# A change to a kernel

A Trainium2 kernel in raw Bass. Each change is traced through the code before it is run; then its result is given, and at the end why.

## The inputs

From the reference program:

~~~python
D_MODEL = 1024
BATCH = 1
SEQ = 256
DEPTH = 1
DEC_BATCH = 8
DEC_SEQ = 1
PAST_LEN = 2048
PAGE_SIZE = 128
MLA_HEADS = 8
Q_LORA = 256
KV_LORA = 128
QK_NOPE = 128
QK_ROPE = 64
V_HEAD = 128
ROPE_THETA = 10000.0
ATTN_SCALE = (QK_NOPE + QK_ROPE) ** -0.5
Q_BLOCK = 128
GLA_HEADS = 4
GLA_DK = 128
GLA_DV = 256
GLA_RANK = 16
GLA_TAU = 16.0
GLA_CHUNK = 64
N_MEM = 256
MEM_HEADS = 4
MEM_HEAD_DIM = 128
N_EXPERTS = 32
TOP_K = 4
D_FF = 1024
SWIGLU_LIMIT = 7.0
SWIGLU_ALPHA = 1.702
EPS = 1e-6
MLA_V_WIDTH = MLA_HEADS * V_HEAD
GLA_K_WIDTH = GLA_HEADS * GLA_DK
GLA_V_WIDTH = GLA_HEADS * GLA_DV
MEM_WIDTH = MEM_HEADS * MEM_HEAD_DIM
IN_SPLITS = (Q_LORA, KV_LORA, QK_ROPE, GLA_K_WIDTH, GLA_K_WIDTH, GLA_V_WIDTH, GLA_V_WIDTH, GLA_RANK, D_MODEL, D_MODEL)
D_IN = Q_LORA + KV_LORA + QK_ROPE + 2 * GLA_K_WIDTH + 2 * GLA_V_WIDTH + GLA_RANK + 2 * D_MODEL
kernel_name = "hybrid_mla_gla_moe_decode_step"
~~~

The reference program's inputs, by name, type and shape:

~~~text
x_prompt: float32 [1, 256, 1024]
x_sample: float32 [8, 1, 1024]
cache_kv_latent: float32 [1, 160, 128, 128]
cache_k_rope: float32 [1, 160, 128, 64]
state_gla: float32 [1, 8, 4, 128, 256]
cache_mem_k: float32 [1, 8, 256, 4, 128]
cache_mem_v: float32 [1, 8, 256, 4, 128]
page_table: int32 [8, 16]
mem_prompt: float32 [1, 256, 1024]
g_attn: float32 [1, 1024]
w_in: float32 [1, 1024, 5584]
g_q: float32 [1, 256]
g_kv: float32 [1, 128]
w_uq: float32 [1, 256, 1536]
w_uk: float32 [1, 128, 8, 128]
w_uv: float32 [1, 128, 8, 128]
w_a2: float32 [1, 16, 512]
b_a: float32 [1, 512]
g_gla: float32 [1, 256]
w_o_mla: float32 [1, 1024, 1024]
w_o_gla: float32 [1, 1024, 1024]
w_out: float32 [1, 1024, 1024]
g_mem: float32 [1, 1024]
w_mk: float32 [1, 1024, 512]
w_mv: float32 [1, 1024, 512]
g_cross: float32 [1, 1024]
w_mq: float32 [1, 1024, 512]
w_mo: float32 [1, 512, 1024]
g_ffn: float32 [1, 1024]
w_router: float32 [1, 1024, 32]
b_router: float32 [1, 32]
w_gate_up: float32 [1, 32, 1024, 2048]
b_gate_up: float32 [1, 32, 2048]
w_down: float32 [1, 32, 1024, 1024]
b_down: float32 [1, 32, 1024]
g_final: float32 [1024]
~~~

## The kernel

This version passes the check below. Parts that the changes do not touch are left out, as marked.

~~~python
from contextlib import ExitStack
import numpy as np
import concourse.bass as bass
from concourse import mybir
ALU = mybir.AluOpType
ACT = mybir.ActivationFunctionType
F32 = mybir.dt.float32
I32 = mybir.dt.int32
U32 = mybir.dt.uint32
AX = mybir.AxisListType.X
P = 128
D = 1024
KC = D // P
PROMPT, SAMPLE = 256, 8
T = PROMPT + SAMPLE
TILES = [(0, 128), (128, 128), (256, 8)]
H_MLA, NOPE, ROPE, LORA = 8, 128, 64, 128
H_GLA, DK, DV, CH = 4, 128, 256, 64
NCH = PROMPT // CH
# ... lines 20 to 32 left out
GAINS = {"g_attn": 0, "g_mem": 8, "g_cross": 16, "g_ffn": 24, "g_final": 32, "g_q": 40, "g_kv": 42, "g_gla": 43, "b_a": 45}
N_GAINS = 49
CONSTS = {}
for _name, _n in [("ident", 128), ("ones", 128), ("count", 64), ("before", 128), ("rot", 128), ("cos", T), ("sin", T),
# ... lines 37 to 39 left out
N_CONST = sum(n for _, n in CONSTS.values())
KEPT = CONSTS["before"][0] + CONSTS["before"][1]
A_NORMED, A_TABLE = 19840, 19840 + KC * T
A_SMALL = A_TABLE + N_CONST - KEPT
MOE_END = 13352
ARENA = MOE_END + 3 * SLOT
assert A_SMALL + 1280 <= ARENA
def constants():
# ... lines 48 to 53 left out
    put("ident", np.eye(P, dtype=f))
# ... lines 55 to 63 left out
    pos = np.concatenate([np.arange(PROMPT), np.full(SAMPLE, PAST)]).astype(f)
# ... lines 65 to 84 left out
EARLY = [f"gv{c}" for c in range(4)] + [f"gq{h}" for h in range(4)] + [f"gk{h}" for h in range(4)] + [f"gv{c}" for c in range(4, 8)]
AT_UNIT = {1: ["pv0"], 2: ["pv1"], 3: ["ol0", "pv2"], 5: ["pv3"], 6: ["ol1"], 7: [f"uv{h}" for h in range(7)]}
TURN_AT_UNIT = {5: ["ks"], 7: [f"v{n}" for n in range(6)]}
LIN = (["cq0", "cq1", "ckv", "kr", "rotk", "mk0"]
       + [f"qn{h}" for h in range(8)] + [f"qr{j}" for j in range(4)] + [f"rot{j}" for j in range(4)]
       + [f"ql{h}" for h in range(8)] + ["qb", "mk1", "own0", "own1", "rep0", "rep1", "mk2", "mk3", "mv0", "mv1"]
# ... lines 91 to 97 stand in the diff
       + [f"mq{h}" for h in range(4)] + ["xs", "xh0", "xh1", "xh2", "xpv0", "xpv1", "xh3", "xpick"]
       + [f"mo{c}" for c in range(8)] + ["lg", "lt0", "lt1", "lt2", "rk"])
LI = {n: i for i, n in enumerate(LIN)}
NORM_CHUNKS = {3: 2, 4: 1, 1: 1}
BY_CHUNK = (5, 6)
TURN = (["gains0", "gains1", "uk0", "uk1"] + [f"m{c}" for c in range(8)]
# ... lines 104 to 109 left out
RING = [("in_a", "kr"), ("uq", "qr3"), ("mk", "mk3"), ("mv", "mv1"), ("gv0", "gv3"), ("gq", "gq3"), ("gk", "gk3"), ("gv1", "gv7"),
        ("uv", "uv7"), ("gg0", "gg3"), ("gg1", "gg7"), ("zm0", "zm3"), ("zm1", "zm7"), ("zg0", "zg3"), ("zg1", "zg7"),
# ... lines 112 to 120 left out
def build(nc, ins, outs, consts, gains):
# ... lines 122 to 126 left out
    with ctx:
        sems = {}
        def S(name):
            if name not in sems:
                sems[name] = ctx.enter_context(nc.semaphore("s_" + name))
            return sems[name]
        def sb(name, n, dt=F32, p=P):
            return ctx.enter_context(nc.sbuf_tensor(name, [p, n], dt))
        B = [ctx.enter_context(nc.psum_tensor(f"bank{i}", [P, 512], F32)) for i in range(8)]
        TURN_BANKS, SCORE_BANK = [B[5], B[6]], B[7]
        SCORE_BANKS = [B[7], B[4]]
# ... lines 138 to 142 left out
        A = sb("arena", ARENA)
        normed = A[:, A_NORMED:A_NORMED + KC * T]
        table = A[:, A_TABLE:A_TABLE + N_CONST - KEPT]
# ... lines 146 to 149 left out
        ident, ones = con("ident"), con("ones")
        def slot(n):
            if n < RING_SLOTS:
                return ring[:, n * SLOT:(n + 1) * SLOT]
            o = {6: MOE_END, 7: 0, 8: MOE_END + SLOT, 9: MOE_END + 2 * SLOT}[n]
            return A[:, o:o + SLOT]
        def view(o, n, b=None):
            v = A[:, o:o + n]
            return v if b is None else v.rearrange("p (a b) -> p a b", b=b)
        X = ring[:, 4 * SLOT:6 * SLOT]
# ... lines 160 to 163 left out
        n_T = normed.rearrange("p (c t) -> p c t", t=T)
        memk = view(0, 1024, NMEM)
        memv = view(1024, 1024, 512)
        squares = view(2048, 2112)
        big2, big3, big4, big5 = (view(4160 + 2112 * i, 2112, T) for i in range(4))
        o = [12608]
        def small(n, b=None):
            v = view(o[0], n, b)
            o[0] += n
            return v
        cq, ckvT, krT, rotk = small(2 * T, T), small(T), small(T), small(T)
# ... lines 175 to 180 left out
        KTl = [view(15408, 1024), view(16432, 1024), view(2048, 1024), view(3072, 1024)]
        KTr = [view(17456, 512), view(17968, 512), view(10496, 512), view(11008, 512)]
        ukT = view(7328, 1024)
        mk_tok = [view(7328 + 512 * i, 512) for i in range(2)]
        own_lat, own_rope = (view(18480 + 256 * i, 256).rearrange("p (b k) -> p b k", k=32) for i in range(2))
        copies = view(1024, 512)
        own_rows = view(19248, 256, 128)
        pages = view(19504, 24)
        idx = A[:, 19528:19544].bitcast(U32).rearrange("p (i b) -> p i b", i=2)
        past = slot(3).rearrange("p (g n) -> p g n", g=2)
        q_blocks = past[:, 1, :].rearrange("p (g n) -> p g n", g=2)[:, :, 0:768].rearrange("p g (c j k) -> p g c j k", c=6, j=4)
        PAST_BANKS = [B[4], B[5], B[6], B[7]]
        exps = view(19728, 4)
        w_r, w_ga, w_a2_sb = view(A_SMALL, 256), view(A_SMALL + 256, 128), A[0:16, A_SMALL + 384:A_SMALL + 896]
        ga = A[0:16, 18816:18816 + T]
        b_r = sb("b_router_sb", NE, p=1)
        def lin_bank(name):
            return B[LI[name] % 4]
# ... lines 199 to 204 left out
        def lin_done(eng, name):
            eng.wait_ge(S("product_out"), LI[name] + 1)
# ... lines 207 to 213 left out
        def w_ready(eng, name):
            n = RI[name]
            eng.wait_ge(S(f"slot{RING_SLOT[n]}_loaded"), 16 * (len(before_in_slot(n)) + 1))
# ... lines 217 to 219 left out
        gain_rows = view(4160 + 512, 128)
        wuk = view(10496, 1024)
        X_BANK = [B[i] for i in (0, 1, 2, 3, 7, 4, 5, 6)]
        row_sums = view(14806, 5)
        square_junk = [view(a, 1024) for a in (8384, 9408, 16432, 17456, 11520)]
# ... lines 225 to 231 left out
        QUERY_BLOCKS = [(1, slice(0, 256)), (0, slice(256, 384))]
        gqT, gkT = view(15408, 1056, T), view(15408 + 1056, 1056, T)
        gla, gb = view(2048, 1056, T), view(2048 + 1056, 1056, T)
        gvT = big5
        q_pairs, q_turned = view(6272, 4 * T, T), view(11552, 4 * T, T)
        ge, gtmp = view(17520, 1056, T), xview(4096, 1056, T)
        states = view(2048, 4096).rearrange("p (h c v) -> p h c v", h=H_GLA, c=NCH)
        q_wide = view(18816, 1024).rearrange("p (h b k) -> p h b k", h=H_GLA, k=32)
        o_smp = xview(5152, 256)
        st_buf = [view(2048 + 1024 * i, 1024, DV) for i in range(4)]
# ... lines 242 to 249 stand in the diff
        gla_out = big4
        mla_out, sig_zm, sig_zg = xview(0, 2112, T), xview(2112, 2112, T), xview(4224, 2112, T)
        qx, xo = view(4160, 1056, T), view(4160 + 1056, 1056, T)
        Kx = view(11520, 8192).rearrange("p (b t n) -> p b t n", b=8, t=2)
        KxT = [view(10496 + 1024 * b, 1024, NMEM) for b in range(8)]
        Vx = [xview(1024 * b, 1024, 512) for b in range(8)]
        xq_wide = view(8384, 1024)
        xov = [view(9408 + 512 * i, 512) for i in range(2)]
        xatt = [view(6272 + 512 * i, 512, NMEM) for i in range(2)]
        xattT = [view(7296 + 512 * i, 512, PROMPT) for i in range(2)]
        xs, xsT = view(2048, 256), view(2304, 256, P)
        xshift, xsum, xinv = (view(2560 + 16 * i, 10) for i in range(3))
        hn_tok = view(4160, 3072, D)
        mo_ = [7232]
        def moe_buf(n, b=None):
            v = view(mo_[0], n, b)
# ... lines 266 to 291 left out
        y_tok = view(4160, 3072, D)
        g_rows, y_junk, y_mean = slot(8)[:, 0:D], slot(9)[:, 0:3072].rearrange("p (i n) -> p i n", n=512), slot(8)[:, D:D + 16]
        Y_BANK = [[B[0], B[1]], [B[2], B[3]], [B[4], B[7]]]
# ... lines 295 to 303 left out
        def _(sp):
            def into(n, nk, cols):
                return slot(n)[:, 0:nk * cols].rearrange("p (c n) -> p c n", c=nk)
# ... lines 307 to 311 left out
            for half in range(2):
                for name, w, at in (("gv", w_in, C_GV), ("gg", w_in, C_GG), ("zm", w_in, C_ZM), ("zg", w_in, C_ZG),
# ... lines 314 to 320 left out
            for n, (name, _) in enumerate(RING):
# ... lines 322 to 326 left out
                sp.dma_start(into(RING_SLOT[n], nk, cols), src).then_inc(S(f"slot{RING_SLOT[n]}_loaded"), 16)
# ... lines 328 to 331 left out
            def load_expert(n, rows, used=None):
                if used is not None:
                    sp.wait_ge(S(f"slot{n}_used"), used)
                sp.dma_start(slot(n).rearrange("p (c n) -> p c n", n=rows.shape[-1]), rows).then_inc(S(f"slot{n}_loaded"), 16)
# ... lines 336 to 343 left out
            def load_gate_up(e, odd, used):
                for j in range(4):
                    load_expert(GATE_UP_SLOT[j][odd], gate_up_of(e, j), used)
# ... lines 347 to 396 left out
            sp.wait_ge(S(f"slot{DOWN_SLOT[0]}_used"), npass * N_DOWN)
            r = GAINS["g_final"]
            sp.dma_start(g_rows, gains[r:r + KC, :].rearrange("(o c) p -> o (c p)", o=1).to_broadcast([P, D])).then_inc(S("g_rows"), 16)
            for tt, (t0, n) in enumerate(TILES):
                dst = y_prompt[0, t0:t0 + n, :] if tt < 2 else y_sample[:, 0, :]
                sp.wait_ge(S("y_rows_out"), tt + 1)
                sp.dma_start(dst, y_tok[0:n, tt, :]).then_inc(S("y_stored"), 16)
            sp.wait_ge(S("y_stored"), 48)
        @block.gpsimd
        def _(pool):
# ... lines 407 to 415 left out
            def store_state(b):
                pool.wait_ge(S("state_new"), b + 1)
                pool.dma_start(o_state_s[0, b].rearrange("h k v -> k h v"), st_buf[b % 4]).then_inc(S(f"state_out{b % 4}"), 16)
# ... lines 419 to 451 left out
            for b in range(8):
                if b == 2:
                    lin_full(pool, "uv7")
                if b >= 4:
                    pool.wait_ge(S(f"state_out{b % 4}"), 16)
# ... lines 457 to 463 left out
            pool.dma_start(o_state_p[0, 0].rearrange("h k v -> k h v"), states[:, :, NCH - 1, :]).then_inc(S("state_p_out"), 16)
# ... lines 465 to 477 left out
            for i in range(4):
                pool.wait_ge(S(f"state_out{i}"), 32)
        @block.tensor
        def _(pe):
# ... lines 482 to 517 left out
            def project(names, ring_name, nk, cols, rhs, width=T, m=P, first=0):
                w_ready(pe, ring_name)
                for j, name in enumerate(names):
                    a = first + m * j
                    open_bank(name)
                    for k in range(nk):
                        mm = nc.tensor.matmul(lin_bank(name)[0:m, 0:width], w(ring_name, nk, cols)[:, k, a:a + m], rhs[:, k, 0:width],
                                              start=(k == 0), stop=(k == nk - 1))
                    mm.then_inc(S("product_full"), 1)
# ... lines 527 to 618 left out
            def past_scores(q):
# ... lines 620 to 622 left out
                for c in range(6):
                    for j in range(4):
                        for a in range(4):
                            rows = slice(32 * a, 32 * a + 32)
                            if c < 4:
                                keys = KTl[j][rows, :].rearrange("p (t c k) -> p c t k", t=8, c=4)[:, c]
                            else:
                                keys = KTr[j][rows, :].rearrange("p (t c k) -> p c t k", t=8, c=2)[:, c - 4]
                            mm = nc.tensor.matmul(PAST_BANKS[a][32 * j:32 * j + 32, 0:256].rearrange("p (t k) -> p t k", t=8),
                                                  q_blocks[rows, q // 2, c, j, :], keys, start=(c == 0), stop=(c == 5))
                mm.then_inc(S("past_scores"), 1)
            def early(*numbers):
                for n in numbers:
                    if n < len(EARLY):
                        group, at = [("gv0", 0), ("gq", 4), ("gk", 8), ("gv1", 12)][n // 4]
                        project([EARLY[n]], group, 8, 512, n_T, first=128 * (n - at))
# ... lines 639 to 645 left out
            project(["mk2", "mk3"], "mk", 8, 512, memT, NMEM, first=2 * P)
# ... lines 647 to 667 left out
            lin("ga", [(w_ga[:, 16 * k:16 * k + 16], n_T[:, k, :]) for k in range(KC)], T, 16)
            early(1)
            lin_done(pe, "ga")
            for h in range(H_GLA):
                lin(f"la{h}", [(w_a2_sb[:, 128 * h:128 * h + 128], ga)], T)
            turn_probs(1)
            def turn_at_unit(u):
                if u == 5:
                    lin_done(pe, "gk3")
                    turn("ks", [(128 * h, gkT[:, h, PROMPT:T]) for h in range(H_GLA)])
# ... lines 678 to 687 left out
            def unit_scores(h):
# ... lines 689 to 692 left out
                half = slice(ROPE * (h % 2), ROPE * (h % 2) + ROPE)
                for qb, cols in QUERY_BLOCKS:
                    out, q0, kw = SCORE_BANKS[h % 2][:, cols], qb * P, (qb + 1) * P
                    nc.tensor.matmul(out, big4[:, h, q0:q0 + P], ckvT[:, 0:kw], start=True, stop=False)
# ... lines 697 to 720 left out
            def past_out(g):
                pe.wait_ge(S("o_past"), g + 1)
                lin(f"ol{g}", [(o_past[:, g, :], ident.rearrange("p (j k) -> p j k", k=32)[:, :, 0:8])], 32)
# ... lines 724 to 740 left out
            lin_done(pe, "att7")
            values_up(7)
            turned(pe, "ks")
            turned(pe, "v4")
            turned(pe, "v5")
            def outer_products(b):
# ... lines 747 to 755 stand in the diff
                for h in range(H_GLA):
                    mm = nc.tensor.matmul(SCORE_BANK[32 * h:32 * h + 32, 0:DV], q_wide[:, h, b, :], st_buf[b % 4][:, h, :],
                                          start=(b == 0), stop=(b == 7))
                mm.then_inc(S("state_read"), 1)
            pe.wait_ge(S("q_wide"), 1)
            for b in range(8):
                outer_products(b)
                if b < 6:
                    project([f"gg{b}"], f"gg{b // 4}", 8, 512, n_T, first=128 * (b % 4))
# ... lines 765 to 768 left out
            for tt in range(2):
                name = f"A{tt}"
                open_bank(name)
                for h in range(H_GLA):
                    for odd in range(2):
                        t0 = P * tt + CH * odd
                        mm = nc.tensor.matmul(lin_bank(name)[CH * odd:CH * odd + CH, CH * h:CH * h + CH], gkT[:, h, t0:t0 + CH],
                                              gqT[:, h, t0:t0 + CH], start=True, stop=True)
                mm.then_inc(S("product_full"), 1)
            pe.wait_ge(S("gla_kout"), 1)
            for tt in range(2):
                turn(f"ko{tt}", [(128 * h, gtmp[:, h, P * tt:P * tt + P]) for h in range(H_GLA)])
# ... lines 781 to 786 stand in the diff
                    for odd in range(2):
                        rows = slice(CH * odd, CH * odd + CH)
                        mm = nc.tensor.matmul(lin_bank(f"kv{2 * h + odd}")[:, DV * tt:DV * tt + DV], ko_tok[rows, tt, 128 * h:128 * h + 128],
# ... lines 790 to 796 stand in the diff
                mm = nc.tensor.matmul(lin_bank("spick")[:, 32 * j:32 * j + 32], o_smp[:, 128 * j:128 * j + 128],
                                      ident.rearrange("p (h k) -> p h k", k=32)[:, :, 0:8], start=True, stop=True)
            mm.then_inc(S("product_full"), 1)
            pe.wait_ge(S("gla_scores"), 1)
            pe.wait_ge(S("states_done"), 1)
            for tt in range(2):
                for pair in range(2):
                    name = f"go{2 * tt + pair}"
                    open_bank(name)
                    for h in (2 * pair, 2 * pair + 1):
                        at = DV * (h % 2)
                        for odd in range(2):
                            rows = slice(CH * odd, CH * odd + CH)
                            mm = nc.tensor.matmul(lin_bank(name)[rows, at:at + DV], AT[rows, tt, h, :], v_tok[rows, tt, DV * h:DV * h + DV],
                                                  start=True, stop=(tt + odd == 0))
                        for odd in range(2):
                            c = 2 * tt + odd
                            rows = slice(CH * odd, CH * odd + CH)
                            if c:
                                mm = nc.tensor.matmul(lin_bank(name)[rows, at:at + DV], gqT[:, h, CH * c:CH * c + CH], states[:, h, c - 1, :],
                                                      start=False, stop=True)
                    mm.then_inc(S("product_full"), 1)
            for name in ("zm", "zg"):
                for half in range(2):
                    project([f"{name}{c}" for c in range(4 * half, 4 * half + 4)], f"{name}{half}", 8, 512, n_T)
                    if (name, half) == ("zm", 0):
                        pe.wait_ge(S("gla_normed"), 1)
                        for h in range(H_GLA):
                            turn(f"gt{h}", [(DV * j + P * tt, o_tok[:, tt, DV * h + 128 * j:DV * h + 128 * j + 128]) for j in range(2) for tt in range(2)])
            for half in range(2):
                project([f"om{c}" for c in range(4 * half, 4 * half + 4)], f"om{half}", 8, 512, big3)
# ... lines 828 to 830 left out
            for half in range(2):
                project([f"og{c}" for c in range(4 * half, 4 * half + 4)], f"og{half}", 8, 512, gla_out)
            pe.wait_ge(S("merged"), 8)
            for c in range(KC):
                project([f"wo{c}"], f"wo{c // 4}", 8, 512, mla_out, first=128 * (c % 4))
# ... lines 836 to 842 left out
            for h in range(4):
                open_bank(f"mq{h}")
                for k in range(KC):
# ... lines 846 to 849 left out
                    mm = nc.tensor.matmul(lin_bank(f"mq{h}")[:, 0:T], w("mq", 8, 512)[:, k, P * h:P * h + P], n_T[:, k, :],
# ... lines 851 to 903 left out
            for g in range(2):
                for h in range(4):
                    mm = nc.tensor.matmul(lin_bank("xpick")[:, 16 * g:16 * g + 16].rearrange("p (j h) -> p h j", h=4)[:, h, :],
                                          xov[g][:, 128 * h:128 * h + 128], ident.rearrange("p (j k) -> p k j", k=32)[:, 4 * g + h, :],
# ... lines 908 to 915 left out
            def turn_rows(g):
                for tt, (t0, n) in enumerate(TILES):
                    turn(f"hn{2 * tt + g}", [(128 * j, n_T[:, 4 * g + j, t0:t0 + n]) for j in range(4)])
# ... lines 919 to 923 left out
            lin("lg", [(w_r[:, 32 * k:32 * k + 32], n_T[:, k, :]) for k in range(KC)], T, NE)
# ... lines 925 to 936 left out
                nc.tensor.matmul(out, con("before"), take[:, tt, :], start=(tt == 0), stop=True)
# ... lines 938 to 943 left out
            def gather():
                for k in range(4):
# ... lines 946 to 949 left out
                    for half in range(2):
                        a, rows = P * (k + 4 * half), slice(32 * half, 32 * half + SAMPLE)
# ... lines 952 to 955 left out
            def gate_up_rows(first, last, e, p, q):
                for k in range(first, last):
                    n = GATE_UP_SLOT[k // 2][e]
                    if k % 2 == 0:
                        pe.wait_ge(S(f"slot{n}_loaded"), 16 * (p * (NE // 2 + 1 - e) + q + 1 + trunk_loads(n)))
# ... lines 961 to 964 left out
                    if k % 2:
                        mm.then_inc(S(f"slot{n}_used"), 1)
# ... lines 967 to 975 left out
            def down_rows(n, p, e, at=None):
                pe.wait_ge(S("hT"), n + 1)
                pe.wait_ge(S("y_rows"), 2 * n + 4)
                for k in range(KC):
                    h, c = k // 4, k % 4
                    j = DOWN_SLOT[h] if at is None else at[h]
                    if c == 0:
                        pe.wait_ge(S(f"slot{j}_loaded"), 16 * (p * N_DOWN + e + 1 if at is None else (p + 1) * (NE // 2 + 1) + trunk_loads(j)))
# ... lines 984 to 987 left out
                    if c == 3:
                        mm.then_inc(S(f"slot{j}_used"), 1)
# ... lines 990 to 1060 left out
            for c in range(KC):
                pe.wait_ge(S("added"), npass * (8 * NE // 2) + max(c - 1, 0))
                nc.tensor.matmul(B[5 + c % 2][:, 0:T], y_rows[:, 128 * c:128 * c + 128], wselT, start=True, stop=True).then_inc(S("scattered"), 1)
# ... lines 1064 to 1069 left out
        def _(act):
            order = [0]
            steps = [0]
            def link(ins):
                steps[0] += 1
                ins.then_inc(S("act_step"), 1)
                act.wait_ge(S("act_step"), steps[0])
            def out(name, dst, func=ACT.Copy, m=P, width=T, src=None, **kw):
                assert LIN[order[0]] == name, name
                order[0] += 1
                lin_full(act, name)
                nc.scalar.activation(dst, lin_bank(name)[0:m, 0:width] if src is None else src, func, **kw).then_inc(S("product_out"), 1)
            def gain(c, n, name):
                act.wait_ge(S("resid_added"), KC * n + c + 1)
                nc.scalar.activation(n_T[:, c, :], h_T[:, c, :], ACT.Copy, scale=gT[:, GAINS[name] + c:GAINS[name] + c + 1]).then_inc(S("gained"), 1)
            def turn_out(name, parts):
                assert TI[name] % 2 == 1, name
                act.wait_ge(S("turn_full"), TI[name] + 1)
                for dst, m, (a, b) in parts:
                    ins = nc.scalar.copy(dst, turn_bank(name)[0:m, a:b])
                ins.then_inc(S("turned_by_act"), 1)
            def root(k, dst):
                act.wait_ge(S("inverse"), k)
                nc.scalar.activation(dst, dst, ACT.Sqrt).then_inc(S("rstd"), 1)
            turn_out("gains1", [(gT[:, 32:N_GAINS], P, (0, N_GAINS - 32))])
            turned(act, "gains0")
            for c in range(KC):
                act.wait_ge(S("x_turned"), c + 1)
                nc.scalar.activation(n_T[:, c, :], X_BANK[c][:, 0:T], ACT.Copy, scale=gT[:, GAINS["g_attn"] + c:GAINS["g_attn"] + c + 1])\
# ... lines 1099 to 1110 left out
            root_of_rows(1, [(slice(0, 2), P), (slice(2, 3), SAMPLE)])
# ... lines 1112 to 1114 left out
            root_of_rows(2, [(slice(3, 5), P)])
            turn_out("uk1", [(ukT[:, 512:1024], P, (0, 512))])
# ... lines 1117 to 1130 left out
            turn_out("krt", [(kr_tok[:, 0:2, :], P, (0, 128)), (kr_tok[0:8, 2, :], 8, (128, 192))])
# ... lines 1132 to 1147 left out
            def probs_out(g):
                for c in range(4):
                    if TI[f"P{g}_{c}"] % 2:
                        turn_out(f"P{g}_{c}", [(past[:, g, 512 * c:512 * c + 512], P, (0, 512))])
            def past_scores_out(q):
                act.wait_ge(S("past_scores"), q + 1)
                for a in range(4):
                    dst = past[:, q // 2, 1024 * (q % 2):1024 * (q % 2) + 1024].rearrange("p (t a k) -> p a t k", t=8, a=4)[:, a]
                    nc.scalar.copy(dst, PAST_BANKS[a][:, 0:256].rearrange("p (t k) -> p t k", t=8)).then_inc(S("past_copied"), 1)
# ... lines 1157 to 1160 left out
            turn_out("mkt1", [(mk_tok[1], P, (0, 512))])
# ... lines 1162 to 1167 left out
            def early(*numbers):
                for n in numbers:
                    if n < len(EARLY):
                        group, c = EARLY[n][:2], int(EARLY[n][2])
                        dst = {"gv": gvT, "gq": gqT, "gk": gkT}[group]
                        out(EARLY[n], dst[:, c, :], scale=float(DK ** -0.5) if group == "gq" else 1.0)
# ... lines 1174 to 1180 left out
            def decay_step(u):
# ... lines 1182 to 1184 left out
                if u == 1:
                    link(nc.scalar.activation(gb, gb, ACT.Exp, scale=-1.0))
                if u == 2:
                    nc.scalar.activation(gb, gb, ACT.Ln, bias=1.0).then_inc(S("softplus"), 1)
                if u == 6:
                    act.wait_ge(S("cumulated"), 4)
# ... lines 1191 to 1196 stand in the diff
                if u == 9:
                    nc.scalar.activation(gb[:, :, 0:PROMPT], gb[:, :, 0:PROMPT], ACT.Exp, scale=-1.0 / 16).then_inc(S("k_factors"), 1)
# ... lines 1199 to 1211 stand in the diff
                    u = 2 * h + qb
                    ins = nc.scalar.activation(att[h % 2][:, cols], att[h % 2][:, cols], ACT.Exp, bias=nmx[:, u:u + 1],
                                               accum_out=nmx[:, 16 + u:17 + u])
                ins.then_inc(S("exped"), 1)
            unit_exp(0)
            for h in range(8):
# ... lines 1218 to 1220 left out
                if TI[f"pt{h}"] % 2:
                    turn_out(f"pt{h}", [(attT[h % 2].rearrange("p a b -> p (a b)"), P, (0, 384))])
# ... lines 1223 to 1239 left out
            for b in range(6):
                out(f"gg{b}", silu_gg[:, b, :], ACT.Silu)
            act.wait_ge(S("state_read"), 8)
            nc.scalar.activation(gla_junk[:, 0:DV], SCORE_BANK[:, 0:DV], ACT.Square, accum_out=gla_sum[:, 8:9]).then_inc(S("o_sample_squared"), 1)
            for tt in range(2):
                out(f"A{tt}", AT[:, tt].rearrange("p h t -> p (h t)"), width=256)
            for tt in range(2):
                if TI[f"ko{tt}"] % 2:
                    turn_out(f"ko{tt}", [(ko_tok[:, tt, :], P, (0, 512))])
# ... lines 1249 to 1261 stand in the diff
            for n in range(4):
                tt, pair = n // 2, n % 2
                lin_full(act, f"go{n}")
                for j in range(2):
                    i = 2 * n + j
                    nc.scalar.activation(gla_junk[:, DV * i:DV * i + DV], lin_bank(f"go{n}")[:, DV * j:DV * j + DV], ACT.Square,
# ... lines 1268 to 1271 left out
            for c in range(KC):
                out(f"zm{c}", sig_zm[:, c, :], ACT.Sigmoid)
                if c == 3:
                    for h in range(H_GLA):
                        if TI[f"gt{h}"] % 2:
                            act.wait_ge(S("turn_full"), TI[f"gt{h}"] + 1)
                            for j in range(2):
                                ins = nc.scalar.activation(gla_out[:, 2 * h + j, 0:PROMPT], turn_bank(f"gt{h}")[:, DV * j:DV * j + DV], ACT.Copy,
# ... lines 1280 to 1288 left out
            for c in range(KC):
# ... lines 1290 to 1292 left out
                for g in range(2):
                    if TI[f"xk{c}_{g}"] % 2:
                        turn_out(f"xk{c}_{g}", [(KxT[c].rearrange("p a b -> p (a b)")[:, 512 * g:512 * g + 512], P, (0, 512))])
# ... lines 1296 to 1305 left out
            def memory_out(h):
                if TI[f"xp{h}"] % 2:
                    turn_out(f"xp{h}", [(xattT[h % 2].rearrange("p a b -> p (a b)"), P, (0, 512))])
# ... lines 1309 to 1317 left out
            if TI["xst"] % 2:
                turn_out("xst", [(xsT.rearrange("p a b -> p (a b)"), P, (0, 256))])
# ... lines 1320 to 1325 left out
            def rows_out(g):
                for tt in range(3):
                    i = 2 * tt + g
                    if TI[f"hn{i}"] % 2:
                        act.wait_ge(S("turn_full"), TI[f"hn{i}"] + 1)
                        for dst, src in hn_parts(i):
                            ins = nc.scalar.copy(dst, src)
# ... lines 1333 to 1347 left out
            if TI["cwt"] % 2:
                turn_out("cwt", [(wselT[0:NE, :], NE, (0, T))])
            def gathered(g):
                act.wait_ge(S("gathered"), g + 1)
                for half in range(2):
                    nc.scalar.copy(xg[:, 4 * half:4 * half + 4, :].rearrange("p a b -> p (a b)"), B[2 + 3 * half][:]).then_inc(S("x_pair"), 1)
            def hidden_out(n):
                act.wait_ge(S("hidden_turned"), n + 1)
                nc.scalar.copy(hT.rearrange("p a b -> p (a b)"), B[3][:]).then_inc(S("hT"), 1)
# ... lines 1357 to 1359 left out
            def down_out(p, e, odd):
                if isinstance(e, int) and e >= N_DOWN:
                    act.wait_ge(S(f"slot{LAST_DOWN_SLOT[odd][1]}_used"), (p + 1) * (NE // 2 + 1))
                else:
                    act.wait_ge(S(f"slot{DOWN_SLOT[1]}_used"), p * N_DOWN + e + 1)
                for half in range(2):
                    nc.scalar.copy(y_rows[CAP * odd:CAP * odd + CAP, 512 * half:512 * half + 512], B[4][CAP * half:CAP * half + CAP, :])\
                        .then_inc(S("y_rows"), 1)
            def expert_pair(q, p, first):
                m = p * (NE // 2) + q
                n = 2 * m
                if not first:
                    hidden_out(n - 1)
                sigmoid(n)
                if not first:
# ... lines 1375 to 1379 left out
                nc.scalar.copy(wselT, B[6][:, 0:T]).then_inc(S("weights_copied"), 1)
# ... lines 1381 to 1407 left out
        def _(dve):
            V = nc.vector
            steps = [0]
            def link(ins):
                steps[0] += 1
                ins.then_inc(S("dve_step"), 1)
                dve.wait_ge(S("dve_step"), steps[0])
            def turn_out(name, parts):
                assert TI[name] % 2 == 0, name
                dve.wait_ge(S("turn_full"), TI[name] + 1)
                for dst, m, (a, b) in parts:
                    ins = V.tensor_copy(dst, turn_bank(name)[0:m, a:b])
                ins.then_inc(S("turned_by_dve"), 1)
            def square(src, dst):
                V.tensor_tensor(dst, src, src, ALU.mult).then_inc(S("squares"), 1)
# ... lines 1423 to 1466 left out
            def input_out(name, dst):
                lin_full(dve, name)
                V.tensor_tensor(dst, lin_bank(name)[:, 0:T], rstd2[:, 0, :], ALU.mult).then_inc(S("product_out"), 1)
# ... lines 1470 to 1485 left out
            for i in range(2):
                V.tensor_scalar(idx[:, i, :], SCORE_BANK[:, 0:8], con("within")[:, i:i + 1], 2.0, ALU.add, ALU.mult).then_inc(S("idx"), 1)
# ... lines 1488 to 1492 left out
            square(ckvT, squares[:, 0:T])
# ... lines 1494 to 1496 left out
            V.tensor_tensor(krT, krT, rotk, ALU.add).then_inc(S("k_roped"), 1)
            scale_by_rms(4, ckvT[:, None, :], ckvT[:, None, :], "g_kv", 1, T, LORA, rstd)
# ... lines 1499 to 1506 left out
            turn_out("ckvt", [(flat(ckv_tok)[:, 0:256], P, (0, 256)), (ckv_tok[0:8, 2, :], 8, (256, 384))])
# ... lines 1508 to 1513 left out
            V.tensor_tensor(q_pairs, q_pairs, q_turned, ALU.add).then_inc(S("q_roped"), 1)
            dve.wait_ge(S("q_roped"), 1)
            lin_done(dve, "ql7")
            V.tensor_tensor(own_lat[:, :, 0:8], big4[:, :, PROMPT:T].rearrange("p h b -> p b h"), bc(ckvT[:, PROMPT:T, None], [P, 8, 8]), ALU.mult)\
                .then_inc(S("q_sample"), 1)
            for odd in range(2):
                half = slice(64 * odd, 64 * odd + 64)
                V.tensor_tensor(own_rope[half, :, odd:8:2], q_pairs[half, :, PROMPT:T].rearrange("p j b -> p b j"),
                                bc(krT[half, PROMPT:T, None], [64, 8, 4]), ALU.mult).then_inc(S("q_sample"), 1)
            lin_full(dve, "qb")
            for g in range(2):
                V.tensor_copy(q_blocks[:, g, 0:4, :, 0:8], lin_bank("qb")[:, 0:256].rearrange("p (c h b) -> p c b h", c=4, b=8)[:, :, 4 * g:4 * g + 4, :])
                for odd in range(2):
                    ins = V.tensor_copy(q_blocks[:, g, 4:6, :, odd:8:2],
                                        lin_bank("qb")[:, 256 + 64 * odd:320 + 64 * odd].rearrange("p (c j b) -> p c b j", c=2, b=8)[:, :, 4 * g:4 * g + 4, :])
# ... lines 1529 to 1531 left out
            V.tensor_tensor(n_T, n_T, bc(rstd2, [P, KC, T]), ALU.mult).then_inc(S("normed"), 1)
            def past_offset(g):
                lin_done(dve, f"own{g}")
                dve.wait_ge(S("past_maxed"), 2 * g + 2)
                link(V.tensor_reduce(past_bias[:, g:g + 1], past_max[:, g, :], AX, ALU.max, negate=True))
                V.tensor_scalar(past_bias[:, g:g + 1], past_bias[:, g:g + 1], ATTN_SCALE, None, ALU.mult).then_inc(S("past_bias"), 1)
            def probs_out(g):
                for c in range(4):
                    if TI[f"P{g}_{c}"] % 2 == 0:
                        turn_out(f"P{g}_{c}", [(past[:, g, 512 * c:512 * c + 512], P, (0, 512))])
            def past_total(g):
                dve.wait_ge(S("past_exp"), g + 1)
                link(V.tensor_tensor(past_sum[:, g:g + 1], past_sum[:, g:g + 1], past_own[:, g:g + 1], ALU.add))
                V.reciprocal(past_inv[:, g:g + 1], past_sum[:, g:g + 1]).then_inc(S("past_inv"), 1)
            def past_out(g):
                lin_done(dve, f"pv{2 * g + 1}")
                dve.wait_ge(S("past_inv"), g + 1)
                link(V.scalar_tensor_tensor(out=o_past[:, g, :], in0=own_rows[:, g, :], scalar=past_own[:, g:g + 1], in1=pv[:, 2 * g, :],
                                            op0=ALU.mult, op1=ALU.add))
                link(V.tensor_tensor(o_past[:, g, :], o_past[:, g, :], pv[:, 2 * g + 1, :], ALU.add))
                V.tensor_scalar(o_past[:, g, :], o_past[:, g, :], past_inv[:, g:g + 1], None, ALU.mult).then_inc(S("o_past"), 1)
            def past_maximum(q):
                dve.wait_ge(S("past_copied"), 4 * q + 4)
                V.tensor_reduce(past_max[:, q // 2, q % 2:q % 2 + 1], past[:, q // 2, 1024 * (q % 2):1024 * (q % 2) + 1024], AX, ALU.max)\
# ... lines 1556 to 1562 left out
            turn_out("mkt0", [(mk_tok[0], P, (0, 512))])
# ... lines 1564 to 1574 left out
            def unit_scores(h):
# ... lines 1576 to 1579 left out
                V.scalar_tensor_tensor(out=s, in0=SCORE_BANKS[h % 2][:, 0:384], scalar=ATTN_SCALE, in1=con("causal"), op0=ALU.mult, op1=ALU.add)\
                    .then_inc(S("scores_read"), 1)
                dve.wait_ge(S("scores_read"), h + 1)
                for qb, cols in QUERY_BLOCKS:
                    u = 2 * h + qb
                    ins = V.tensor_reduce(nmx[:, u:u + 1], s[:, cols], AX, ALU.max, negate=True)
# ... lines 1586 to 1593 left out
            def unit_turned(h):
                if TI[f"pt{h}"] % 2 == 0:
                    turn_out(f"pt{h}", [(flat(attT[h % 2]), P, (0, 384))])
            pr = slice(0, PROMPT)
            def recurrence_step(u):
# ... lines 1599 to 1601 left out
                if u in (4, 5):
                    for h in (2 * u - 8, 2 * u - 7):
                        V.tensor_tensor_scan(gb[:, h, 0:PROMPT], con("carry"), gla[:, h, 0:PROMPT], 0.0, ALU.mult, ALU.add).then_inc(S("cumulated"), 1)
                if u in (6, 7):
                    dve.wait_ge(S("cumulated"), 4)
                    for h in (2 * u - 12, 2 * u - 11):
                        bh = gb[:, h, 0:PROMPT].rearrange("p (c t) -> p c t", c=NCH)
                        V.tensor_tensor(gtmp[:, h, 0:PROMPT].rearrange("p (c t) -> p c t", c=NCH), bc(bh[:, :, CH - 1:CH], [P, NCH, CH]), bh,
                                        ALU.subtract).then_inc(S("to_chunk_end"), 1)
                if u == 9:
                    lin_done(dve, "gq3")
                    dve.wait_ge(S("decays"), 1)
                    V.tensor_tensor(gqT[:, :, pr], gqT[:, :, pr], ge[:, :, pr], ALU.mult)
                if u == 10:
                    lin_done(dve, "gk3")
                    dve.wait_ge(S("k_factors"), 1)
# ... lines 1618 to 1640 stand in the diff
                if h < 7:
                    unit_scores(h + 1)
                if h in (3, 6):
                    past_out(h // 6)
                unit_turned(h)
                if h < 7:
# ... lines 1647 to 1650 left out
            for b in range(8):
# ... lines 1652 to 1655 left out
                for h in range(4):
                    ins = V.scalar_tensor_tensor(out=st[:, h, :], in0=st[:, h, :], scalar=ge[:, h, t:t + 1],
                                                 in1=B[5 + h // 2][:, DV * (h % 2):DV * (h % 2) + DV], op0=ALU.mult, op1=ALU.add)
                ins.then_inc(S("state_new"), 1)
            dve.wait_ge(S("o_sample_squared"), 1)
            inverse_of_mean(slice(8, 9))
            lin_done(dve, "A1")
            AT3 = AT.rearrange("p c h t -> p (c h) t")
            link(V.tensor_scalar(AT3, AT3, 3.0e38, -3.0e38, ALU.min, ALU.max))
            V.tensor_tensor(AT3, AT3, bc(con("upto")[:, None, :], [P, 8, CH]), ALU.mult).then_inc(S("gla_scores"), 1)
# ... lines 1666 to 1678 stand in the diff
            lin_done(dve, "go3")
            dve.wait_ge(S("gla_root"), 1)
            for i in range(8):
                o_head = o_tok[:, i // 4, DV * (i % 4):DV * (i % 4) + DV]
                ins = V.tensor_scalar(o_head, o_head, gla_scale[:, i:i + 1], None, ALU.mult)
            ins.then_inc(S("gla_normed"), 1)
            lin_done(dve, "gg7")
            for j in range(2):
                smp = gla_out.rearrange("p (h j) t -> p j h t", j=2)[:, j, :, PROMPT:T]
                gate_smp = silu_gg.rearrange("p (h j) t -> p j h t", j=2)[:, j, :, PROMPT:T]
                V.scalar_tensor_tensor(out=smp, in0=smp, scalar=gT[:, GAINS["g_gla"] + j:GAINS["g_gla"] + j + 1], in1=gate_smp,
                                       op0=ALU.mult, op1=ALU.mult)
            for h in range(H_GLA):
                if TI[f"gt{h}"] % 2 == 0:
                    dve.wait_ge(S("turn_full"), TI[f"gt{h}"] + 1)
                    for j in range(2):
                        ins = V.scalar_tensor_tensor(out=gla_out[:, 2 * h + j, 0:PROMPT], in0=turn_bank(f"gt{h}")[:, DV * j:DV * j + DV],
                                                     scalar=gT[:, GAINS["g_gla"] + j:GAINS["g_gla"] + j + 1],
                                                     in1=silu_gg[:, 2 * h + j, 0:PROMPT], op0=ALU.mult, op1=ALU.mult)
                    ins.then_inc(S("turned_by_dve"), 1)
                else:
                    turned(dve, f"gt{h}")
                    V.tensor_tensor(gla_out[:, 2 * h:2 * h + 2, 0:PROMPT], gla_out[:, 2 * h:2 * h + 2, 0:PROMPT],
                                    silu_gg[:, 2 * h:2 * h + 2, 0:PROMPT], ALU.mult).then_inc(S("gla_gated"), 1)
            lin_done(dve, "om7")
            link(V.tensor_tensor(mla_out, mla_out, sig_zm, ALU.mult))
            for c in range(KC):
                lin_done(dve, f"og{c}")
                link(V.tensor_tensor(big2[:, c, :], big2[:, c, :], sig_zg[:, c, :], ALU.mult))
                V.tensor_tensor(mla_out[:, c, :], mla_out[:, c, :], big2[:, c, :], ALU.add).then_inc(S("merged"), 1)
            residuals = [0]
            def add_to_residual(parts_of, between=None):
                for c in range(KC):
                    residuals[0] += 1
                    V.tensor_tensor(h_T[:, c, :], h_T[:, c, :], parts_of(c), ALU.add).then_inc(S("resid_added"), 1)
# ... lines 1714 to 1723 left out
            def keys_turned(c):
                for g in range(2):
                    if TI[f"xk{c}_{g}"] % 2 == 0:
                        turn_out(f"xk{c}_{g}", [(flat(KxT[c])[:, 512 * g:512 * g + 512], P, (0, 512))])
# ... lines 1728 to 1739 left out
            def memory_shift(h):
                dve.wait_ge(S("x_scores"), h + 1)
                V.tensor_reduce(xshift[:, 2 * h:2 * h + 2], SCORE_BANKS[h % 2][:].rearrange("p (a b) -> p a b", a=2), AX, ALU.max, negate=True)\
# ... lines 1743 to 1749 left out
            def memory_turned(h):
                if TI[f"xp{h}"] % 2 == 0:
                    turn_out(f"xp{h}", [(flat(xattT[h % 2]), P, (0, 512))])
# ... lines 1753 to 1756 left out
            V.tensor_reduce(xshift[:, 8:9], lin_bank("xs")[:, 0:NMEM], AX, ALU.max, negate=True).then_inc(S("x_sample_max"), 1)
# ... lines 1758 to 1765 left out
            if TI["xst"] % 2 == 0:
                turn_out("xst", [(flat(xsT), P, (0, 256))])
# ... lines 1768 to 1778 left out
            def rows_out(g):
                for tt in range(3):
                    i = 2 * tt + g
                    if TI[f"hn{i}"] % 2 == 0:
                        dve.wait_ge(S("turn_full"), TI[f"hn{i}"] + 1)
                        for dst, src in hn_parts(i):
                            ins = V.tensor_copy(dst, src)
# ... lines 1786 to 1791 left out
            link(V.tensor_reduce(eyes[:, 0:NE], ident.rearrange("p (j e) -> p e j", j=4), AX, ALU.add))
# ... lines 1793 to 1805 left out
            V.tensor_reduce(take, over_k, AX, ALU.add).then_inc(S("taken"), 1)
            V.memset(wselT, 0.0).then_inc(S("weights_copied"), 1)
            V.tensor_copy(rstd_tok[:, 0:2], logits[:, 0:2, NE])
            for p0 in (0, 32):
                V.tensor_copy(rstd_tok[p0:p0 + SAMPLE, 2:3], logits[0:SAMPLE, 2, NE:NE + 1])
# ... lines 1811 to 1817 left out
            V.tensor_reduce(cw[:, :, 0:NE], over_k, AX, ALU.add).then_inc(S("routed"), 1)
# ... lines 1819 to 1847 left out
            def add_scattered(m, first, last):
                for c in range(first, last):
                    dve.wait_ge(S("scattered"), 8 * m + c + 1)
                    V.tensor_tensor(h_T[:, c, :], h_T[:, c, :], B[5 + c % 3][:, 0:T], ALU.add).then_inc(S("added"), 1)
            def hidden(n, p, q, odd):
                dve.wait_ge(S(f"slot{GATE_UP_SLOT[3][odd]}_used"), p * (NE // 2 + 1 - odd) + q + 1)
                V.tensor_scalar(gate, B[0][:], 7.0, None, ALU.min).then_inc(S("gate"), 1)
                V.tensor_scalar(up, B[1][:], 7.0, -7.0, ALU.min, ALU.max).then_inc(S("up_clipped"), 1)
                dve.wait_ge(S("gate"), n + 1)
                dve.wait_ge(S("up_clipped"), n + 1)
                V.scalar_tensor_tensor(out=up, in0=up, scalar=1.0, in1=gate, op0=ALU.add, op1=ALU.mult).then_inc(S("gated_up"), 1)
# ... lines 1859 to 1882 left out
            with dve.If(npass > 1):
                with dve.Fori(1, npass) as p:
                    V.tensor_scalar(posm, posm, float(-CAP), None, ALU.add).then_inc(S("next_ranks"), 1)
# ... lines 1886 to 1891 left out
            for c in range(KC):
                dve.wait_ge(S("scattered"), npass * (8 * NE // 2) + c + 1)
                V.tensor_tensor(h_T[:, c, :], h_T[:, c, :], B[5 + c % 2][:, 0:T], ALU.add).then_inc(S("added"), 1)
# ... lines 1895 to 1918 left out
def kernel(**inputs):
# ... lines 1920 to 1922 left out
    arrays, ins = {}, []
# ... lines 1924 to 1927 left out
    rows = np.concatenate([np.ascontiguousarray(inputs[name]).reshape(-1, P) for name in GAINS])
# ... lines 1929 to 1937 left out
~~~

## The check

Each version is built for the chip and then run in the instruction-level simulator with its race detector on. The run must end, and the outputs must be finite and agree with the reference within bounds. A version can fail by a data race, a semaphore race, a deadlock, NaN or inf, wrong values, a read of memory that it has not written, or a refusal by the build. The simulator fills memory that was never written with NaN and refuses most reads of bytes that still belong to an earlier tile.

## Change 1, to the kernel above

~~~diff
--- before.py
+++ after.py
@@ -91,7 +91,7 @@
        + EARLY[0:1] + ["ga"] + EARLY[1:2] + [f"la{h}" for h in range(4)]
        + [n for h in range(8) for n in EARLY[2 + 2 * h:4 + 2 * h] + AT_UNIT.get(h, []) + [f"att{h}"]]
        + ["uv7"] + [f"gg{b}" for b in range(6)] + ["A0", "A1"]
-       + [f"kv{n}" for n in range(8)] + ["gg6", "gg7", "spick"]
+       + [f"kv{n}" for n in range(6)] + ["gg6", "kv6", "kv7", "gg7", "spick"]
        + [f"go{n}" for n in range(4)]
        + [f"zm{c}" for c in range(8)] + [f"zg{c}" for c in range(8)]
        + [f"om{c}" for c in range(8)] + [f"og{c}" for c in range(8)] + [f"wo{c}" for c in range(8)]
@@ -242,8 +242,16 @@
         v_tok = xview(0, 2048, D)
         ko_tok = xview(2048, 1024, 512)
         AT = xview(3072, 512).rearrange("p (c h t) -> p c h t", c=2, h=H_GLA)
-        vs_tok, ks_tok = A[64:72, A_SMALL + 256:A_SMALL + 1280], A[64:72, 14816:15328]
-        k_rows = slot(3)[64:72, :].rearrange("p (b n) -> p b n", b=SAMPLE)
+        vs_tok, ks_tok, row_mask = view(A_SMALL + 256, 256), view(14816, 128), view(14944, 32)
+        k_rows = slot(3)[:, 0:1024].rearrange("p (b n) -> p b n", b=SAMPLE)
+        def row_parts(name):
+            if name == "ks":
+                return [(ks_tok[32 * h:32 * h + SAMPLE, :], SAMPLE, (128 * h, 128 * h + 128)) for h in range(H_GLA)]
+            n = int(name[1])
+            c, g = n // 2, n % 2
+            if n < 4:
+                return [(v_tok[:, c, 512 * g:512 * g + 512], P, (0, 512))]
+            return [(vs_tok[32 * h:32 * h + SAMPLE, :], SAMPLE, (DV * (h % 2), DV * (h % 2) + DV)) for h in (2 * g, 2 * g + 1)]
         o_tok = view(12608, 2048, D)
         gla_junk = xview(6144, 2048)
         silu_gg = big5
@@ -747,9 +755,9 @@
                 if b:
                     pe.wait_ge(S("state_new"), b)
                 pe.wait_ge(S("k_rows"), b + 1)
-                for h in range(H_GLA):
-                    mm = nc.tensor.matmul(B[5 + h // 2][:, DV * (h % 2):DV * (h % 2) + DV], k_rows[:, b, 128 * h:128 * h + 128],
-                                          vs_tok[:, DV * h:DV * h + DV], start=True, stop=True)
+                for h in (0, 2, 1, 3):
+                    rows = slice(32 * h, 32 * h + SAMPLE)
+                    mm = nc.tensor.matmul(B[5 + h // 2][:, DV * (h % 2):DV * (h % 2) + DV], k_rows[rows, b, :], vs_tok[rows, :], start=True, stop=True)
                 mm.then_inc(S("kv_sample"), 1)
             def state_times_q(b):
                 pe.wait_ge(S("state_new"), b + 1)
@@ -781,6 +789,8 @@
             turned(pe, "ko0")
             turned(pe, "ko1")
             for h in range(H_GLA):
+                if h == 3:
+                    project(["gg6"], "gg1", 8, 512, n_T, first=256)
                 for odd in range(2):
                     open_bank(f"kv{2 * h + odd}")
                 for tt in range(2):
@@ -790,7 +800,7 @@
                                               v_tok[rows, tt, DV * h:DV * h + DV], start=True, stop=True)
                         if tt == 1:
                             mm.then_inc(S("product_full"), 1)
-            project(["gg6", "gg7"], "gg1", 8, 512, n_T, first=256)
+            project(["gg7"], "gg1", 8, 512, n_T, first=384)
             pe.wait_ge(S("o_sample"), 1)
             open_bank("spick")
             for j in range(2):
@@ -1191,6 +1201,8 @@
                     nc.scalar.activation(ge[:, :, 0:PROMPT], gb[:, :, 0:PROMPT], ACT.Exp, scale=1.0 / 16)
                 if u == 7:
                     nc.scalar.activation(ge[:, :, PROMPT:T], gla[:, :, PROMPT:T], ACT.Exp, scale=1.0 / 16).then_inc(S("decays"), 1)
+                if u == 7:
+                    nc.scalar.mul(ks_tok, ident, 0.0).then_inc(S("ks_cleared"), 1)
                 if u == 8:
                     act.wait_ge(S("to_chunk_end"), 4)
                     nc.scalar.activation(gtmp[:, :, 0:PROMPT], gtmp[:, :, 0:PROMPT], ACT.Exp, scale=1.0 / 16)
@@ -1199,13 +1211,7 @@
             def rows_of_unit(u):
                 for name in TURN_AT_UNIT.get(u, []):
                     if TI[name] % 2:
-                        if name == "ks":
-                            dst, m = ks_tok, 8
-                        else:
-                            n = int(name[1])
-                            c, g = n // 2, n % 2
-                            dst, m = (v_tok[:, c, 512 * g:512 * g + 512], P) if n < 4 else (vs_tok[:, 512 * g:512 * g + 512], 8)
-                        turn_out(name, [(dst, m, (0, 512))])
+                        turn_out(name, row_parts(name))
             def unit_exp(h):
                 act.wait_ge(S("shifted"), h + 1)
                 for qb, cols in QUERY_BLOCKS:
@@ -1249,13 +1255,14 @@
             act.wait_ge(S("gla_inverse"), 1)
             link(nc.scalar.activation(gla_scale[:, 8:9], gla_scale[:, 8:9], ACT.Sqrt))
             nc.scalar.activation(o_smp, SCORE_BANK[:, 0:DV], ACT.Copy, scale=gla_scale[:, 8:9]).then_inc(S("o_sample"), 1)
-            for i in range(4):
-                act.wait_ge(S(f"state_out{i}"), 32)
             for n in range(8):
                 h, odd = n // 2, n % 2
+                if n == 6:
+                    out("gg6", silu_gg[:, 6, :], ACT.Silu)
+                if odd == 0:
+                    act.wait_ge(S(f"state_out{h}"), 32)
                 out(f"kv{n}", states[:, h, odd:4:2, :], src=lin_bank(f"kv{n}")[:].rearrange("p (c v) -> p c v", c=2))
-            for c in (6, 7):
-                out(f"gg{c}", silu_gg[:, c, :], ACT.Silu)
+            out("gg7", silu_gg[:, 7, :], ACT.Silu)
             act.wait_ge(S("gla_qk"), 1)
             out("spick", gla_out.rearrange("p (h j) t -> p j h t", j=2)[:, :, :, PROMPT:T],
                 src=lin_bank("spick")[:, 0:64].rearrange("p (j h b) -> p j h b", j=2, h=H_GLA))
@@ -1618,23 +1625,19 @@
                     V.tensor_tensor(gtmp[:, :, pr], gtmp[:, :, pr], gkT[:, :, pr], ALU.mult).then_inc(S("gla_kout"), 1)
                 if u == 11:
                     V.tensor_tensor(gkT[:, :, pr], gkT[:, :, pr], gb[:, :, pr], ALU.mult).then_inc(S("gla_qk"), 1)
+                if u == 10:
+                    link(V.tensor_reduce(row_mask, ident.rearrange("p (j e) -> p e j", j=4), AX, ALU.add))
                 if u in (12, 13):
                     turned(dve, "ks")
                     for b in range(4 * u - 48, 4 * u - 44):
-                        V.tensor_scalar(k_rows[:, b, :], ks_tok, ident[64:72, 64 + b:65 + b], None, ALU.mult).then_inc(S("k_rows"), 1)
+                        V.tensor_scalar(k_rows[:, b, :], ks_tok, row_mask[:, b:b + 1], None, ALU.mult).then_inc(S("k_rows"), 1)
                 if u == 15:
                     link(V.memset(q_wide, 0.0))
                     V.tensor_copy(q_wide.rearrange("p h b k -> p h (b k)")[:, :, 0:256:33], gqT[:, :, PROMPT:T]).then_inc(S("q_wide"), 1)
             def rows_of_unit(u):
                 for name in TURN_AT_UNIT.get(u, []):
                     if TI[name] % 2 == 0:
-                        if name == "ks":
-                            dst, m = ks_tok, 8
-                        else:
-                            n = int(name[1])
-                            c, g = n // 2, n % 2
-                            dst, m = (v_tok[:, c, 512 * g:512 * g + 512], P) if n < 4 else (vs_tok[:, 512 * g:512 * g + 512], 8)
-                        turn_out(name, [(dst, m, (0, 512))])
+                        turn_out(name, row_parts(name))
             unit_scores(0)
             unit_probs(0)
             for h in range(8):
@@ -1666,13 +1669,13 @@
             for tt in range(2):
                 if TI[f"ko{tt}"] % 2 == 0:
                     turn_out(f"ko{tt}", [(ko_tok[:, tt, :], P, (0, 512))])
-            lin_done(dve, "kv7")
-            for c in range(1, NCH):
-                for h in range(4):
+            for h in range(4):
+                lin_done(dve, f"kv{2 * h + 1}")
+                for c in range(1, NCH):
                     ins = V.scalar_tensor_tensor(out=states[:, h, c, :], in0=states[:, h, c - 1, :], scalar=ge[:, h, CH * c + CH - 1:CH * c + CH],
                                                  in1=states[:, h, c, :], op0=ALU.mult, op1=ALU.add)
-                if c < NCH - 1:
-                    link(ins)
+                    if h < 3 or c < NCH - 1:
+                        link(ins)
             ins.then_inc(S("states_done"), 1)
             dve.wait_ge(S("gla_squared"), 8)
             inverse_of_mean(slice(0, 8))
~~~

### Trace

1. The diff, hunk by hunk.
- `LIN`: `gg6` moves between `kv5` and `kv6`; `LI` and banks `B[LI % 4]` of `gg6`, `kv6`, `kv7` shift.
- Views: `vs_tok` [128, 256], `ks_tok` [128, 128] at 14816, new `row_mask` [128, 32] at 14944, `k_rows` [128, 8, 128] in `slot(3)`; new `row_parts` puts head h on partitions 32h..32h+7.
- PE `outer_products`: heads in order 0, 2, 1, 3, operands on partitions 32h..32h+7, into `B[5]`, `B[6]`.
- PE: `gg6` projected before the h = 3 kv pair, `gg7` after.
- ACT u == 7: `ks_tok` zeroed, increments `ks_cleared`.
- ACT and DVE `rows_of_unit`: use `row_parts`.
- ACT kv loop: `gg6` at n = 6, `state_out{h}` waits per head.
- DVE u == 10 writes `row_mask`; u = 12, 13 write `k_rows` on 128 partitions.
- DVE state recurrence: head outer, chunk inner, new `lin_done` and `link`.

2. Order of `LIN`. Let `kv0` have index K. Then kv0..kv5 are K..K+5, `gg6` K+6, `kv6` K+7, `kv7` K+8, `gg7` K+9, `spick` K+10. PE increments `product_full` for kv0..kv5, then `gg6` at `if h == 3`, then kv6, kv7, `gg7`. ACT calls `out` in the same order, with `gg6` at `n == 6`, so the assert `LIN[order[0]] == name` holds. `kv6` and `kv7` take banks (K+7) % 4 and (K+8) % 4, which differ, and reuse those of kv3 and kv4. ACT empties those without waiting on anything later from PE, so no cycle arises. The body of `open_bank` is left out.

3. `state_out` waits. `states[:, h]` covers 2048 + 1024h to 2048 + 1024h + 1024, exactly `st_buf[h]`. For h = 0, kv0 writes chunks 0, 2 and kv1 chunks 1, 3, both behind `act.wait_ge(S("state_out0"), 32)`; h = 3 follows `state_out3`. The value 32 is the two stores b = h and b = h + 4. Each write is behind the wait for its own buffer.

4. DVE recurrence. `lin_done(dve, "kv1")` waits for `product_out` ≥ K+2, covering kv0 and kv1; for h = 3 it waits for K+9, covering kv6 and kv7. Each step after a head's first reads `states[:, h, c - 1, :]` from the step before. Trips (0,1) to (3,2) are linked, eleven in all; trip (3,3) is not and carries `states_done` alone. The read-after-write chain is closed by `link(ins)`.

5. `row_mask`. The reduce gives `row_mask[p, e]` = 1 where p % 32 = e. It is linked at u = 10, before its use at u = 12. On partition 32h + r, column b is 1 only for r = b, the wanted selection. Words 14944..14975 lie inside the old `ks_tok` range 14816..15327, now on all partitions; `row_sums` ends at 14810 and `gqT` starts at 15408. `o_tok` ends at 14655. Views in the lines left out could overlap and are not judged.

6. The clear of `ks_tok`. `nc.scalar.mul(ks_tok, ident, 0.0)` writes all 128 partitions; shapes match at [128, 128]. The diff adds one increment of `ks_cleared` and no wait on it on any engine. The DVE read at u = 12 covers all 128 partitions, so it needs the clear before the copy of "ks" and both before the read. Is the clear ordered against that copy? `TURN_AT_UNIT` puts "ks" at unit 5. The parity of `TI["ks"]` is in lines left out, as are the calls of `decay_step` and `rows_of_unit`. With `decay_step` numbered like `recurrence_step` (0..15, two per head), u = 7 falls in head 3, ahead of unit 5.
- Odd parity: the copy is on ACT, later in the queue. `turn_out` waits only on `turn_full`, but `unit_exp` for later heads and its `exped` increments lie between. PE's turn of "ks" comes after probability turns that rest on those increments.
- Even parity: DVE copies; DVE's `unit_probs` of head 5 rests on `exped`, incremented by ACT instructions issued after the clear.
In both cases the order rests on a later ACT increment standing for an earlier ACT write. The Trainium skill, page "PSUM — Partial Sum Buffer", states that the ScalarE queue is strict FIFO and that engine-attached increments fire on completion; it does not say that a later completion covers an earlier write. No printed line closes this for certain; a race is possible, not shown.

7. Partition shift of the copies. The source is `turn_bank(name)[0:8, ...]`, the destinations start at 0, 32, 64, 96. All are quadrant starts, one input only; the old code moved 0..7 to 64..71. PE reads only `vs_tok[rows, :]`, eight written partitions per head, behind `turned(pe, "v4")` and `turned(pe, "v5")`. No unwritten row of `vs_tok` is read. One new exposure: `vs_tok` now covers `A_SMALL + 256` to `+ 512` on partitions 0..7, where `w_ga` and `w_a2_sb` live. Their readers `ga` and `la0..3` precede, on PE, the turns `v4`, `v5` at unit 7, whose `turn_full` the copy waits for. Matmuls complete in program order, so that overwrite is ordered.

8. `k_rows` in `slot(3)[:, 0:1024]`. It overlaps `past[:, 0, :]`, as the old partitions 64..71 did over the whole slot. The new range is narrower in columns and wider in partitions. The last readers of `past` group 0 are `pv0`, `pv1` at units 1, 2; `past_out(0)` at h = 3 has `lin_done(dve, "pv1")`, ahead of u = 12. The value of `SLOT` is left out.

9. The outer products. Before, all four matmuls took operands from partitions 64..71, one row tile. Now, for b = 0:
- h = 0: rows 0..7, `B[5][:, 0:256]`
- h = 2: rows 64..71, `B[6][:, 0:256]`
- h = 1: rows 32..39, `B[5][:, 256:512]`
- h = 3: rows 96..103, `B[6][:, 256:512]`
The Trainium skill, page "TensorE: Matmul & The Clock Gate", states that the row tile follows the operands' start partition and that matmuls on different row groups run concurrently, starting a few nanoseconds apart. So these are four row tiles. Each output spans 128 partitions, all four quadrants. h = 0 and h = 1 share bank 5; h = 2 and h = 3 share bank 6. The Trainium skill, page "PSUM — Partial Sum Buffer", states that different row tiles may not access one bank at once, that software must synchronise them, and that such writes into one bank and quadrant raise a collision; disjoint columns give no protection. Is there a wait between h = 0 and h = 1? The loop holds none: the only increment is `mm.then_inc(S("kv_sample"), 1)` after h = 3. One 256-column matmul on another row tile in between does not separate them. The passing `past_scores` gives each row tile its own `PAST_BANKS[a]`, and the kv matmuls a bank per `odd`; this loop does not. The same holds for b = 4 and b = 7. The written-bits do no harm, as every matmul has `start=True, stop=True`.

10. Weighing. The bank conflict of step 9 stands on every trip and every schedule, since no semaphore lies between two row tiles writing bank 5. The unwaited clear of step 6 comes earlier but is only possible, and would also be a data race. Steps 2 to 5, 7 and 8 close. The forecast is a data race, a PSUM bank conflict in `outer_products(0)`.

Verdict before the run: it fails with a data race (chance of passing: 17 in 100).

### Result

The version failed with a data race.

~~~text
PsumBankConflict: PSUM bank conflict (core 0): PE WRITE(bank5) and the earlier PE WRITE(bank5) both use PSUM bank 5, partitions 0-31, and nothing orders them: the earlier instruction is PE instruction #1027 and engine PE is only synchronized with PE instructions through #1025. PSUM collision: two Tensor Engine matmuls from different row tiles (stationary operands at SBUF partitions 0 and 32, tiling mode 32x128) write the same PSUM bank quadrant (partitions 0-127 and 0-127) without ordering. The PE array runs different row tiles of one tiling mode concurrently; on trn2 this is NRT error 1004 (PSUM_COLLISION) at 4 or more fp32 columns per matmul and silently wrong sums at 1-2 columns.
Prior Instruction I-2192 :  PE Matmult wait:S[s_k_rows]>=1 out=[dt.float32@bank5_set:[[512, 128], [1, 256]]] in=[dt.float32@arena_set+24018:[[25640, 8], [1, 256]], dt.float32@ring_set+12288:[[24576, 8], [1, 128]]] start_tensor_calc=True stop_tensor_calc=True tile_size=(32, 128) tile_position=(0, 0) 
Current Instruction I-2194 :  PE Matmult out=[dt.float32@bank5_set+256:[[512, 128], [1, 256]]] in=[dt.float32@arena_set+844498:[[25640, 8], [1, 256]], dt.float32@ring_set+798720:[[24576, 8], [1, 128]]] start_tensor_calc=True stop_tensor_calc=True tile_size=(32, 128) tile_position=(32, 0) 
~~~

## Trying a fix

Step 9 found it. Instruction I-2192 is head 0 of `outer_products(0)`, on row tile (0, 0) into `bank5`; I-2194 is head 1, on tile (32, 0) into columns 256 to 511. PE is synchronized only through #1025, short of #1027. Heads 2 and 3 share `B[6]` alike, on every trip, so both pairs need a completion wait.

~~~diff
--- before.py
+++ after.py
@@ -757,6 +757,10 @@
                 pe.wait_ge(S("k_rows"), b + 1)
                 for h in (0, 2, 1, 3):
+                    if h == 1:
+                        pe.wait_ge(S("outer_even"), 2 * b + 2)
                     rows = slice(32 * h, 32 * h + SAMPLE)
                     mm = nc.tensor.matmul(B[5 + h // 2][:, DV * (h % 2):DV * (h % 2) + DV], k_rows[rows, b, :], vs_tok[rows, :], start=True, stop=True)
+                    if h % 2 == 0:
+                        mm.then_inc(S("outer_even"), 1)
                 mm.then_inc(S("kv_sample"), 1)
             def state_times_q(b):
~~~

Heads 0 and 2 each add one to `outer_even`, so the wait for 2b + 2 before head 1 counts exactly the matmuls issued so far and cannot deadlock. It orders head 1 after head 0 in bank 5 and head 3 after head 2 in bank 6. Between trips, `state_new` stands as before. One more semaphore is taken. The remaining risk is a fault hidden later, in the kv order, the recurrence or an overlap in left-out views. Chance of passing: 82 in 100.

The patched version passed the check.

The run confirms that waiting for heads 0 and 2 before head 1 clears the bank fault; the patched version was not run on a chip. It cures the fault and keeps the four partition groups, giving up overlap between the even and odd heads. The forecast's "exactly the matmuls issued so far" is false: `outer_even` counts only even heads, not heads 1 and 3 of earlier trips. `ks_cleared` still has no printed wait. The order between trips rests on left-out lines: DVE must wait for `kv_sample` before it increments `state_new`, and that wait is not printed.

## Why change 1 failed

The rule comes from the Trainium skill, page "PSUM — Partial Sum Buffer": matmuls of different row tiles may not write one bank and quadrant at once, and software must order them. The original loop was safe because all its operands lay on partitions 64..71, one row tile.

A chip would be harmed too: that skill page gives error 1004 at four or more fp32 columns, and these matmuls write 256.

The trace in hindsight. Step 9 decided it and holds; the shared banks it lists stand on all eight trips.

Step 2 rested on the left-out `open_bank`. Step 6 guessed the call points of `decay_step` and left the parity of `TI["ks"]` open. Step 7 assumed the left-out turns of `v4` and `v5`, and it named the new overlap too narrowly: `w_ga` spans all 128 partitions, so the rows written in `vs_tok` now also fall on it at partitions 32..39 and 96..103. Step 8 inferred the readers of `past` group 0 from names.

The clear of `ks_tok` with no printed wait on `ks_cleared` was not shown to be a fault: the message does not name it, and the patched version passed with the clear unchanged. The pass does not prove that hunk alone. The bank 6 pair, heads 2 and 3, was not reached in the failing run; in the patched version the wait before head 1 also stands between them.

To carry over. When a change spreads matmul operands over different 32-partition starts, list the row tile, PSUM bank and output quadrants of each matmul. Two row tiles of one tiling mode that write one bank and quadrant need between them an explicit drain or a wait that shows the earlier matmul complete, or separate banks or quadrants; other columns or a matmul in between do not order them.
